# A change to a kernel

A Trainium2 kernel in raw Bass. Each change is traced through the code before it is run; then its result is given, and at the end why.

## The inputs

From the reference program:

~~~python
D_MODEL = 1024
BATCH = 1
SEQ = 512
DEPTH = 1
DEC_BATCH = 8
DEC_SEQ = 8
PAST_LEN = 4096
PAGE_SIZE = 128
POOL_WIDTH = D_MODEL // 2
POOL_WINDOWS = (2, 4, 8, 16)
N_POOL_GROUPS = len(POOL_WINDOWS)
POOL_GROUP = POOL_WIDTH // N_POOL_GROUPS
POOL_HIST = max(POOL_WINDOWS) - 1
N_HEADS = 8
HEAD_DIM = 64
ATTN_WIDTH = N_HEADS * HEAD_DIM
MOBA_BLOCK = 256
MOBA_TOPK = 3
Q_BLOCK = 128
ATTN_SCALE = HEAD_DIM ** -0.5
MIX_IN = POOL_WIDTH + 3 * ATTN_WIDTH
MIX_WIDTH = POOL_WIDTH + ATTN_WIDTH
N_GROUPS = 4
EXPERTS_PER_GROUP = 8
N_EXPERTS = N_GROUPS * EXPERTS_PER_GROUP
EXPERT_TOPK = 2
D_FF_EXPERT = D_MODEL // 2
ROW_BLOCK = 128
EPS = 1e-6
kernel_name = 'hymba_pool_moba_hmoe_step'
_drawn_inputs = setup_inputs
def setup_inputs(seed: int = 0) -> dict:
    key = jax.random.key(seed)
    ks = jax.random.split(key, 32)
    f32 = jnp.float32
    D = D_MODEL
    n_pages = PAST_LEN // PAGE_SIZE
    n_used = DEC_BATCH * n_pages
    n_phys = n_used + max(1, n_used // 4)
    def nrm(k, shape, scale):
        return jax.random.normal(k, shape, f32) * scale
    return {
        'x_prompt': nrm(ks[0], (BATCH, SEQ, D), 1.0),
        'x_sample': nrm(ks[1], (DEC_BATCH, DEC_SEQ, D), 1.0),
        'cache_k': nrm(ks[2], (DEPTH, n_phys, PAGE_SIZE, N_HEADS, HEAD_DIM), 1.0),
        'cache_v': nrm(ks[3], (DEPTH, n_phys, PAGE_SIZE, N_HEADS, HEAD_DIM), 1.0),
        'state_pool': nrm(ks[4], (DEPTH, DEC_BATCH, POOL_HIST, POOL_WIDTH), 1.0),
        'page_table': jax.random.permutation(ks[5], n_phys)[:n_used].reshape(DEC_BATCH, n_pages).astype(jnp.int32),
        'c_prompt': nrm(ks[6], (BATCH, D), 1.0),
        'c_sample': nrm(ks[7], (DEC_BATCH, D), 1.0),
        'w_ada': nrm(ks[8], (DEPTH, D, 6 * D), 0.5 * D ** -0.5),
        'b_ada': nrm(ks[9], (DEPTH, 6 * D), 0.01),
        'g_attn_norm': 1.0 + nrm(ks[10], (DEPTH, D), 0.02),
        'w_in': nrm(ks[11], (DEPTH, D, MIX_IN), D ** -0.5),
        'g_q': 1.0 + nrm(ks[12], (DEPTH, HEAD_DIM), 0.02),
        'g_k': 1.0 + nrm(ks[13], (DEPTH, HEAD_DIM), 0.02),
        'w_pool': nrm(ks[14], (DEPTH, N_POOL_GROUPS, POOL_GROUP, POOL_GROUP), POOL_GROUP ** -0.5),
        'pool_scale': 1.0 + nrm(ks[15], (DEPTH, POOL_WIDTH), 0.02),
        'w_out': nrm(ks[16], (DEPTH, MIX_WIDTH, D), MIX_WIDTH ** -0.5),
        'g_ffn_norm': 1.0 + nrm(ks[17], (DEPTH, D), 0.02),
        'w_group': nrm(ks[18], (DEPTH, D, N_GROUPS), D ** -0.5),
        'b_group': nrm(ks[19], (DEPTH, N_GROUPS), 0.01),
        'w_expert': nrm(ks[20], (DEPTH, D, N_EXPERTS), D ** -0.5),
        'b_expert': nrm(ks[21], (DEPTH, N_EXPERTS), 0.01),
        'w_gate': nrm(ks[22], (DEPTH, N_EXPERTS, D, D_FF_EXPERT), D ** -0.5),
        'w_up': nrm(ks[23], (DEPTH, N_EXPERTS, D, D_FF_EXPERT), D ** -0.5),
        'w_down': nrm(ks[24], (DEPTH, N_EXPERTS, D_FF_EXPERT, D), D_FF_EXPERT ** -0.5),
    }
def setup_inputs(seed=0):
    import zlib
    import numpy as np
    out = dict(_drawn_inputs(seed))
    spreads = {}
    factors = {'cache_v': 3.164,
     'b_ada': 3.716,
     'g_attn_norm': 2.992,
     'g_q': 8.0,
     'g_k': 2.809,
     'pool_scale': 8.0,
     'g_ffn_norm': 5.665,
     'b_group': 8.0,
     'b_expert': 31.433}
    for name, (base, spread) in spreads.items():
        noise = np.random.default_rng([zlib.crc32(name.encode()), seed]).standard_normal(out[name].shape)
        drawn = base * np.exp(spread * noise) if base else spread * noise
        out[name] = jnp.asarray(drawn.astype(out[name].dtype))
    for name, factor in factors.items():
        out[name] = (out[name] * factor).astype(out[name].dtype)
    return out
~~~

## The kernel

This version passes the check below. Parts that the changes do not touch are left out, as marked.

~~~python
import concourse.bass as bass
from concourse import mybir
from contextlib import ExitStack
import numpy as np
D = 1024
NP, NB, NQ = 512, 8, 8
NS = NB * NQ
NT = NP + NS
KT = D // 128
NSEQ = 1 + NB
PW, AW, HD, NH = 512, 512, 64, 8
HIST = 15
PAST, PAGE, BLK, TOPK = 4096, 128, 256, 3
# ... lines 14 to 25 left out
U = 4096
US = HIST + NQ
# ... lines 28 to 38 left out
def build_kernel(nc, d, o):
# ... lines 40 to 43 left out
    with ctx:
        def sb(name, shape, dt=f32):
            return ctx.enter_context(nc.sbuf_tensor(name, shape, dt))
        def sem(name):
            return ctx.enter_context(nc.semaphore(name))
        ring = sb("ring", [128, 6 * U])
        wbuf = sb("wbuf", [128, U])
        xP = wbuf[:, :].rearrange("p (k t) -> p k t", k=KT)
# ... lines 52 to 55 left out
        hP, hS = sb("hP", [128, KT, NP]), sb("hS", [128, KT, NS])
        mP, mS = hP, hS
        qP, kP = sb("qP", [128, 4, NP]), sb("kP", [128, 4, NP])
        vP = sb("vP", [128, NP // 128, AW])
        qS, kS = sb("qS", [128, 4, NS]), sb("kS", [128, 4, NS])
        vS = sb("vS", [128, AW])
        modT = sb("modT", [128, 6 * KT, NSEQ])
        big = sb("big", [128, PAST + 128 + 33 * 64])
        L = big[:, 0:PAST + 128]
# ... lines 65 to 70 left out
        cst = sb("cst", [128, CW])
        C = {n: cst[:, a:a + w] for n, (a, w) in CL.items()}
# ... lines 73 to 79 stand in the diff
        g1, g2 = gcols[:, 0:KT], gcols[:, KT:2 * KT]
        gq, gk = gcols[:, 2 * KT:2 * KT + 1], gcols[:, 2 * KT + 1:2 * KT + 2]
# ... lines 82 to 90 left out
        qst = part[:, 0:256].rearrange("p (s j c) -> p s j c", s=2, j=4)
        wrt = uxr[:, 1536:1536 + KT * 64].rearrange("p (k n) -> p k n", k=KT)
# ... lines 93 to 98 stand in the diff
        win1, win2 = (vP[:, :, :].rearrange("p a b -> p (a b)")[:, i * UW:(i + 1) * UW] for i in range(2))
# ... lines 100 to 108 left out
        B = [ctx.enter_context(nc.psum_tensor(f"bank{i}", [128, 512], f32)) for i in range(8)]
        h2d = nc.dram_tensor("h2d", (2 * NT, 512), f32, kind="Internal").ap()
        y2 = nc.dram_tensor("y2", (4 * NT, 512), f32, kind="Internal").ap()
        s = {n: sem(n) for n in (
            "small", "x_in", "filled", "wpool_in", "zeroed", "silu", "ada_part", "ada_copied", "ada_cols",
# ... lines 114 to 120 stand in the diff
            "routeS", "routeS_copied", "route_scoresS", "h_scaled2", "h2_ready", "h2_turn",
# ... lines 122 to 125 left out
        slot_full = [sem(f"slot_full{i}") for i in range(6)]
# ... lines 127 to 130 left out
        e_full = [[sem(f"e_full{p}{i}") for i in range(3)] for p in range(2)]
        slot = [ring[:, i * U:(i + 1) * U].rearrange("p (k n) -> p k n", k=KT) for i in range(6)]
        win_slot = (4, 5, 2, 3)
# ... lines 134 to 142 left out
        wo = [ring[:, i * U:(i + 1) * U].rearrange("p (k n) -> p k n", k=4) for i in (4, 3)]
        eslot = [[ring[:, i * U:(i + 1) * U] for i in three] for three in ((1, 2, 0), (5, 3, 4))]
        def chain(eng, sm, start=0):
            n = [0]
            def then(ins):
                n[0] += 1
                ins.then_inc(sm, 1)
                eng.wait_ge(sm, start + n[0])
# ... lines 151 to 222 left out
        def sp_pages(ap):
            return nc.values_load_multi_w_load_instructions(
# ... lines 225 to 235 stand in the diff
        def _(sp):
            sp.sem_inc(s["kv_used"], KVS)
            sp.dma_start(cT.rearrange("p (k s) -> p k s", s=NSEQ), d["cT"].rearrange("(k p) s -> p k s", p=128)).then_inc(s["small"], 16)
# ... lines 239 to 243 left out
            w_ada, w_in = d["w_ada"], d["w_in"]
# ... lines 245 to 263 left out
            def pair_loads(pr):
                for y in range(4 * NCH):
# ... lines 266 to 282 left out
                    if x == 21:
                        sp.wait_ge(s["tails_staged"], 5)
                        sp.dma_start(o["poolS"], tails).then_inc(s["stored"], 16)
# ... lines 286 to 304 stand in the diff
            wg, wu, wd = d["w_gate"], d["w_up"], d["w_down"]
            def load_expert(e, p, blk=None):
                for i, w in enumerate((wg, wu, wd)):
                    if blk is not None:
# ... lines 309 to 325 stand in the diff
            sp.wait_ge(s["count_ready"], 1)
# ... lines 327 to 475 left out
        pieces = [(qS[:, :, :].rearrange("p j t -> p (j t)"), 0), (kS[:, :, :].rearrange("p j t -> p (j t)"), 1)]
        pieces += [(qP[:, m, :], 0) for m in range(4)] + [(kP[:, m, :], 1) for m in range(4)]
# ... lines 478 to 498 stand in the diff
            act.wait_ge(s["zeroed"], 3)
            act.activation(scT[:, 0:KT * NSEQ], cT, ACT.Silu).then_inc(s["silu"], 1)
# ... lines 501 to 508 left out
            def head_square(i):
                x = pieces[i][0]
                act.activation(hsq[i][:, 0:x.shape[1]], x, ACT.Square).then_inc(s["hsq"], 1)
            def head_root(i):
                w = pieces[i][0].shape[1]
# ... lines 514 to 528 stand in the diff
                act.wait_ge(s["o_sum"], pr + 1)
# ... lines 530 to 564 left out
                act.activation(On, B[4][:, 0:256], ACT.Copy, scale=rinv).then_inc(s["o_scaled"], 1)
                act.wait_ge(s["oT"], pr + 1)
                act.sem_inc(s["settle"], 1)
                oT = B[2][:, 256:512].rearrange("p (s j c) -> p j s c", s=2, c=32)
                for h in range(2):
# ... lines 570 to 575 stand in the diff
                    for h in range(2):
                        act.activation(late_parts[h], B[7][:, 256 * h:256 * h + 256], ACT.Copy).then_inc(s["ada_copied"], 1)
# ... lines 578 to 588 stand in the diff
                        head_square(i)
                if x - 1 in ypool_at:
                    g = ypool_at[x - 1]
                    act.wait_ge(s["ypool"], g + 1)
                    act.activation(mP[:, g, :], B[5 + g % 2][:, :], ACT.Copy, scale=pscale[:, g:g + 1])
                    act.activation(mS[:, g, :], B[7 - 4 * (g % 2)][:, 0:NS], ACT.Copy, scale=pscale[:, g:g + 1])\
                        .then_inc(s["ypool_out"], 1)
                if x - 1 in z_at:
                    i, m = z_at[x - 1]
                    act.wait_ge(s["zP"], 4 * i + m + 1)
                    if (i, m) == (3, 0):
                        act.wait_ge(s["normed"], 6)
                    dst = (uX[:, m, HIST:HIST + NP], qP[:, m, :], kP[:, m, :], vP[:, m, :])[i]
# ... lines 602 to 609 stand in the diff
# ... lines 610 to 612 left out
# ... lines 613 to 620 stand in the diff
                        turned_out_p(x - 2)
                    if x % 2 == 0 and 0 <= x // 2 - 2 < 16:
                        e = x // 2 - 2
                        j, i = pairs[e]
                        act.wait_ge(s["p_valued"], e + 1)
                        act.activation(mP[:, 4 + j, 128 * i:128 * i + 128], B[3][:, 128:256], ACT.Copy).then_inc(s["p_stored"], 1)
                    if x % 2 == 0 and x // 2 < 16:
                        e = x // 2
                        w = 128 * (pairs[e][1] + 1)
                        for h in range(2):
                            z = 6 * (e % 2) + h
                            act.wait_ge(s["p_neg"], 2 * e + h + 1)
                            act.activation(plog[e % 2][h][:, 0:w], plog[e % 2][h][:, 0:w], ACT.Exp, bias=pst[:, z:z + 1],
                                           accum_out=pst[:, z + 2:z + 3]).then_inc(s["p_exp"], 1)
                if g in square2_at:
                    m = square2_at[g]
                    act.wait_ge(s["res1"], KT + m + 1)
                    if m >= 2:
                        act.wait_ge(s["sq_summed"], m - 1)
                    act.activation(sqt[m % 2], xP[:, m, :], ACT.Square).then_inc(s["squared2"], 1)
# ... lines 641 to 648 stand in the diff
            act.wait_ge(s["res1S"], 2)
            act.wait_ge(s["stored"], 5 * 16)
# ... lines 651 to 672 left out
# ... lines 673 to 678 stand in the diff
            act.activation(XT[0], B[0][:, :], ACT.Copy).then_inc(s["xT_ready"], 1)
# ... lines 680 to 695 left out
        def _(dve):
# ... lines 697 to 700 left out
            def ada_add(u, bank):
                dve.wait_ge(s["ada_cols"], u + 1)
                dve.tensor_tensor(modT[:, 4 * u:4 * u + 4, :], bank[:, 0:4 * NSEQ].rearrange("p (c s) -> p c s", s=NSEQ),
                                  bcol[:, 4 * u:4 * u + 4].unsqueeze(2).to_broadcast([128, 4, NSEQ]), ALU.add)\
                    .then_inc(s["ada_done"], 1)
            for u in range(4):
                ada_add(u, B[2 + u % 2])
            dve.wait_ge(s["ada_done"], 6)
# ... lines 709 to 734 stand in the diff
            nb = C["newbias"].rearrange("p (b t) -> p b t", b=NB // 2)
            def dve_pair(pr, point):
# ... lines 737 to 744 left out
                def new_keys():
                    dve.wait_ge(s["new_scored"], pr + 1)
                    dve.wait_ge(s["newT"], pr + 1)
                    dve.tensor_tensor_reduce(L[:, PAST:PAST + NS], B[3][:, 0:NS], nb[:, ds(pr, 1), :].rearrange("p a t -> p (a t)"),
                                             1.0, FLOOR, ALU.add, ALU.max, nmax).then_inc(s["new_out"], 1)
# ... lines 750 to 758 stand in the diff
# ... lines 759 to 805 left out
            def beside(x):
                if x in cols_at:
                    ada_add(4 + cols_at[x], B[7])
                if x in pool_at:
# ... lines 810 to 820 stand in the diff
                    for h in range(2):
                        lgt, z = plog[e % 2][h][:, 0:w], 6 * (e % 2) + h
                        if x % 2 == 0:
# ... lines 824 to 828 left out
                            dve.wait_ge(s["p_logits"], 2 * e + h + 1)
                            dve.tensor_reduce(pst[:, z:z + 1], lgt, AX.X, ALU.max, negate=True).then_inc(s["p_neg"], 1)
                        else:
                            dve.wait_ge(s["p_exp"], 2 * e + h + 1)
# ... lines 833 to 847 stand in the diff
                    dve.scalar_tensor_tensor(xP[:, m, :], B[5 + m % 2][:, :], modT[:, 2 * KT + m, 0:1], xP[:, m, :],
                                             ALU.mult, ALU.add).then_inc(s["res1"], 1)
                if g in sum2_at:
# ... lines 851 to 854 left out
                    else:
# ... lines 856 to 861 stand in the diff
# ... lines 862 to 864 left out
                if g in (124, 125):
# ... lines 866 to 868 left out
# ... lines 869 to 877 stand in the diff
# ... lines 878 to 1000 left out
            dve.tensor_tensor(blks[:, :, 2, :].rearrange("p (t k) b -> p t k b", k=2),
# ... lines 1002 to 1007 stand in the diff
# ... lines 1008 to 1028 left out
            def join_sample(f, bank, need):
# ... lines 1030 to 1032 left out
                then(dve.tensor_tensor(
                    add, bank.rearrange("p k (b q) -> p k b q", b=NB),
# ... lines 1035 to 1040 stand in the diff
                    dve.wait_ge(s["c_turned"], 2 * c + h + 1)
                    dve.scalar_tensor_tensor(xP[:, k, :], join_bank[c][h][:, :], modT[:, 5 * KT + k, 0:1], xP[:, k, :],
# ... lines 1043 to 1048 left out
            for t in range(TT):
                if t < TT - 1:
                    combine(t + 1)
                for f in range(2):
                    dve.wait_ge(s["c_turned"], NJ + 2 * t + f + 1)
                    bank = B[2 * (t % 2) + f]
# ... lines 1055 to 1063 left out
        def _(pe):
            pe.sem_inc(s["ada_done"], 2)
# ... lines 1066 to 1069 left out
            pe.sem_inc(s["newT"], 1)
            pe.sem_inc(s["o_sum"], 1)
            pe.sem_inc(s["o_scaled"], 1)
            pe.sem_inc(s["oT_out"], 1)
# ... lines 1074 to 1077 left out
            def ada_part(bank, w):
                for k in range(KT):
                    j = k % 4
                    last = pe.matmul(bank[32 * j:32 * j + 32, :], scT[:, NSEQ * k:NSEQ * k + 32], w[:, k, :], start=k < 4, stop=k >= 4)
                last.then_inc(s["ada_part"], 1)
# ... lines 1083 to 1095 left out
            def pool_tile(m, bank, k):
                return pe.matmul(bank[:, :], slot[4][:, k, 128 * m:128 * m + 128], hP[:, k, :], start=k == 0, stop=k == KT - 1)
            pe.wait_ge(s["h_scaled"], 1)
            pe.wait_ge(slot_full[4], 16)
            for k in range(KT):
# ... lines 1101 to 1122 stand in the diff
                if i in (5, 8, 9):
                    pe.wait_ge(s["hroot"], 8 if i > 5 else 4)
                if i in (4, 7):
# ... lines 1126 to 1143 stand in the diff
                            last = pe.matmul(B[3][32 * j:32 * j + 32, 0:NS], qst[:, i, j, :], kS[:, j, :], start=i == 0, stop=i == 1)
                    last.then_inc(s["new_scored"], 1)
# ... lines 1146 to 1151 stand in the diff
                    for i in range(2):
# ... lines 1153 to 1198 left out
                last.then_inc(s["o_sum"], 1)
                pe.wait_ge(s["o_scaled"], pr + 2)
                pe.transpose(B[2][:, 256:384], On[:, 0:128], C["ident"])
# ... lines 1202 to 1207 stand in the diff
                    for i in range(4):
                        last = pe.matmul(B[7][:, NSEQ * i:NSEQ * (i + 1)], late_parts[i // 2][:, 128 * (i % 2):128 * (i % 2) + 128],
                                         C["sel"], start=True, stop=True)
                    last.then_inc(s["ada_cols"], 1)
                if x in late_at:
# ... lines 1213 to 1215 left out
                    if j == 0:
                        pe.wait_ge(s["zP_out"], 1)
                    if j == 4:
                        pe.wait_ge(s["hroot"], 6)
                    if j == 6:
# ... lines 1221 to 1228 stand in the diff
                    g = ypool_at[x]
                    if g == 0:
# ... lines 1231 to 1237 stand in the diff
                    pe.matmul(B[7 - 4 * (g % 2)][:, 0:NS], wpool[:, g, :], uxs[:, g, :, HIST:US], start=True, stop=True)\
                        .then_inc(s["ypool"], 1)
                if x in z_at:
                    i, m = z_at[x]
                    if m == 0 and i:
                        pe.wait_ge(s["zP_out"], 4 * i)
# ... lines 1244 to 1248 left out
                    for k in range(KT):
# ... lines 1250 to 1252 left out
                        else:
# ... lines 1254 to 1262 stand in the diff
                pe.wait_ge(s["p_prob"], f + 1)
                if f:
                    pe.wait_ge(s["p_turned_out"], f)
                for t in range(i + 1):
# ... lines 1267 to 1274 stand in the diff
                        e = x // 2 - 2
                        j, i = pairs[e]
                        pe.wait_ge(s["p_turned_out"], 2 * e + 2)
                        pe.wait_ge(s["new_out"], g // 32 + 1)
# ... lines 1279 to 1286 left out
                    if x % 2 == 0 and x // 2 < 16:
                        e = x // 2
                        j, i = pairs[e]
# ... lines 1290 to 1314 stand in the diff
                    pe.wait_ge(s["res1"], KT + max(m - 1, 0))
# ... lines 1316 to 1325 left out
                if g == 123:
# ... lines 1327 to 1329 left out
                                      start=k == 0, stop=False)
# ... lines 1331 to 1338 stand in the diff
                    last = pe.matmul(B[7][64 * h:64 * h + 64, :], mS[:, k, :], wo[1][:, k - 4, 512 * h:512 * h + 512],
# ... lines 1340 to 1377 left out
            pe.wait_ge(s["hot"], 1)
# ... lines 1379 to 1384 stand in the diff
                        last = pe.matmul(bank[64 * h:64 * h + 64, 0:MAXBLK], rows[:, x, :], blks[:, x, c, :],
                                         start=x == 0, stop=x == 2 * TT - 1)
# ... lines 1387 to 1392 stand in the diff
            list_sum(B[3], 2).then_inc(s["weights_summed"], 1)
            def turn_rows(p):
                for c in range(4):
                    last = pe.transpose(B[0][:, 128 * c:128 * c + 128], Xg[p][:, 128 * c:128 * c + 128], C["ident"])
                last.then_inc(s["x_turned"], 1)
            pe.wait_ge(gathered[0], 16)
            turn_rows(0)
            def pe_expert(i, p):
                xv = XT[p].rearrange("q (c h r) -> q c h r", c=4, h=2)
                pe.wait_ge(s["xT_ready"], 2 * i + p + 1)
                for w in range(2):
                    pe.wait_ge(e_full[p][w], 16 * i + 16)
# ... lines 1405 to 1509 left out
    gq, gk = (_np.concatenate([a[n][0], a[n][0]])[:, None] for n in ("g_q", "g_k"))
# ... lines 1511 to 1519 left out
        "w_ada": units(a["w_ada"][0]), "w_in": units(a["w_in"][0]), "w_out": tiles(a["w_out"][0].reshape(2, 512, D)), "w_pool": a["w_pool"][0],
# ... lines 1521 to 1539 left out
~~~

## The check

Each version is built for the chip and then run in the instruction-level simulator with its race detector on. The run must end, and the outputs must be finite and agree with the reference within bounds. A version can fail by a data race, a semaphore race, a deadlock, NaN or inf, wrong values, a read of memory that it has not written, or a refusal by the build. The simulator fills memory that was never written with NaN and refuses most reads of bytes that still belong to an earlier tile.

## Change 1, to the kernel above

~~~diff
--- before.py
+++ after.py
@@ -73,7 +73,7 @@
         ones = sb("ones", [128, 128])
         cT = big[:, 6150:6150 + KT * NSEQ]
         tblS = sb("tblS", [128, 2, MAXBLK + 3], u32)
-        scT = tblS[:, :, :].rearrange("p h b -> p (h b)")[:, 0:96].bitcast(f32)
+        scT = sb("scT", [128, 96])
         part = sb("part", [128, 512])
         coef = part[:, 256:256 + KT * NSEQ].rearrange("p (k s) -> p k s", s=NSEQ)
         gcols = sb("gcols", [128, 2 * KT + 2 + 4 + 6 * KT])
@@ -93,6 +93,7 @@
         brt = uxr[:, 2048:2084]
         zr, halves = uxr[:, 2176:2176 + NT], uxr[:, 2176 + NT:2212 + NT]
         late_parts = [part[:, 256:512], mS[:, 0:4, :].rearrange("p k t -> p (k t)")]
+        last_parts = [hP[:, 5, 256 * h:256 * h + 256] for h in range(2)]
         wpool = hP[:, 4, :].rearrange("p (g n) -> p g n", g=4)
         hist = big[:, 5640:5640 + 4 * NB * HIST].rearrange("p (g b t) -> p g b t", g=4, b=NB)
         tails = vP[:, :, :].rearrange("p a b -> p (a b)")[:, 2 * UW:2 * UW + 4 * NSEQ * HIST]
@@ -114,7 +115,7 @@
             "ada_done", "squared", "sums", "rooted", "h_scaled", "h_ready", "zP", "zS", "zS_copied", "zS_turned", "zP_out", "zS_out",
             "placed", "tails_staged", "hsq", "hsum", "hroot", "normed", "pooled", "ypool", "ypool_out",
             "q_staged", "new_scored", "new_out", "kv_used", "s_out", "g_summed", "exp_bias", "probs", "turned", "turned_out",
-            "newT", "newT_out", "o_sum", "rinv_ready", "o_scaled", "oT", "oT_out", "x_back",
+            "newT", "newT_out", "o_sum", "rinv_ready", "o_scaled", "oT", "oT_out", "x_back", "xP_back",
             "p_scores", "p_logits", "p_neg", "p_exp", "p_prob", "p_turned", "p_turned_out", "p_out", "p_valued", "p_stored",
             "wo_full0", "wo_full1", "mixP", "mixS", "mixS_copied", "mixS_turned", "res1", "res1S", "squared2",
             "sq_summed", "sums2", "rooted2", "rms_spread", "rms_out", "sqS_done", "sumS_ready", "sumS_out", "rootS", "h2S_ready",
@@ -225,11 +226,11 @@
                 ap, engines=(mybir.EngineType.SP,), min_val=0, max_val=d["v"].shape[0] - 1,
                 skip_runtime_bounds_check_because="a page table names pages of the pool")[1]
         uxs = uX[:, :, HIST + NP:UW].rearrange("p g (b t) -> p g b t", b=NB)
-        late_load = (10, 19, 26, 28, 35, 37, 44, 55)
-        late_slot = (4, 4, 5, 4, 5, 4, 5, 5)
-        late_nth = (2, 3, 2, 4, 3, 5, 4, 5)
-        late_before = (0, 1, 0, 2, 3, 4, 5, 7)
-        late_at = {13: 0, 22: 1, 29: 2, 31: 3, 38: 4, 40: 5, 49: 6, 57: 7}
+        late_load = (10, 19, 24, 28, 37, 41)
+        late_slot = (4, 4, 5, 4, 5, 4)
+        late_nth = (2, 3, 2, 4, 3, 5)
+        late_before = (0, 1, 0, 2, 3, 4)
+        late_at = {14: 0, 23: 1, 28: 2, 32: 3, 41: 4, 45: 5}
         cols_at = {g + 1: j for g, j in late_at.items()}
         block = ctx.enter_context(nc.Block())
         @block.sync
@@ -286,19 +287,19 @@
                     if x == 66:
                         sp.wait_ge(s["normed"], 10)
                         sp.dma_start(ring[:, 4 * U:5 * U], d["w_out"][0]).then_inc(s["wo_full0"], 16)
-                    if x == 67:
-                        sp.dma_start(wbuf[:, :], d["xP"]).then_inc(s["x_back"], 16)
-                    if x == 69:
+                    if x == 68:
+                        sp.dma_start(wbuf[:, :], d["xP"]).then_inc(s["xP_back"], 16)
+                    if x == 74:
                         sp.wait_ge(s["ypool_out"], 4)
                         sp.dma_start(uxr[:, NT:NT + KT * NS], d["xS"]).then_inc(s["x_back"], 16)
                         sp.dma_start(uxr[:, 1536:1536 + KT * 64], d["w_route"]).then_inc(s["x_back"], 16)
                         sp.dma_start(brt, d["b_route"]).then_inc(s["x_back"], 16)
-                    if x == 72:
+                    if x == 84:
                         sp.dma_start(o["kT"].rearrange("(j p) t -> p j t", p=128)[:, :, 0:NP], kP[:, :, :]).then_inc(s["stored"], 16)
-                    if x == 75:
+                    if x == 88:
                         sp.wait_ge(s["zP_out"], 16)
                         sp.dma_start(o["v"][0:NP, :].rearrange("(r p) n -> p r n", p=128), vP[:, :, :]).then_inc(s["stored"], 16)
-                    if x == 80:
+                    if x == 96:
                         sp.dma_start(ring[:, 3 * U:4 * U], d["w_out"][1]).then_inc(s["wo_full1"], 16)
             for pr in range(NB // 2):
                 pair_loads(pr)
@@ -309,17 +310,21 @@
                         sp.wait_ge(s[("gate_done", "gate_up", "down")[i]], blk + 1)
                     sp.dma_start(eslot[p][i], w[ds(e, 1), :, :].rearrange("a q n -> (a q) n")).then_inc(e_full[p][i], 16)
             sp.wait_ge(s["p_stored"], 16)
-            sp.dma_start(eslot[1][0], wg[1]).then_inc(e_full[1][0], 16)
+            sp.dma_start(ring[:, 5 * U:6 * U], w_ada[10]).then_inc(slot_full[5], 16)
             for i, w in enumerate((wg, wu, wd)):
                 sp.wait_ge(s["kv_used"], 2 * NCH * NB + 2 * i + 2)
                 sp.dma_start(eslot[0][i], w[0]).then_inc(e_full[0][i], 16)
             sp.wait_ge(s["mixP"], 2 * KT)
             sp.wait_ge(s["mixS"], 1)
-            sp.dma_start(eslot[1][1], wu[1]).then_inc(e_full[1][1], 16)
+            sp.dma_start(ring[:, 3 * U:4 * U], w_ada[11]).then_inc(slot_full[3], 16)
             sp.dma_start(eslot[1][2], wd[1]).then_inc(e_full[1][2], 16)
             sp.wait_ge(s["zeroed"], 5)
             sp.dma_start(y2.rearrange("(p j) n -> p j n", p=128), zeros.unsqueeze(1).to_broadcast([128, 4 * NT // 128, 512]))\
                 .then_inc(s["filled"], 16)
+            sp.wait_ge(s["ada_part"], 11)
+            sp.dma_start(eslot[1][0], wg[1]).then_inc(e_full[1][0], 16)
+            sp.wait_ge(s["ada_part"], 12)
+            sp.dma_start(eslot[1][1], wu[1]).then_inc(e_full[1][1], 16)
             with sp.Fori(1, NE // 2 - 1) as i:
                 for p in range(2):
                     load_expert(2 * i + p, p, 2 * i + p - 2)
@@ -478,21 +483,31 @@
         hsq = [vP[:, 0, 0:256], vP[:, 1, 0:256]] + [vP[:, m, :] for m in range(4)]
         hsq += [ring[:, 4 * U + 512 * m:4 * U + 512 * (m + 1)] for m in range(4)]
         hrt = [vP[:, 2, 0:256], vP[:, 3, 0:256]] + hsq[2:]
-        square_at = {30: (2, 3), 34: (4, 5), 42: (6, 7), 44: (8, 9)}
-        sum_at = {32: (2, 3), 36: (4, 5), 46: (6, 7), 48: (8, 9)}
-        root_at = {33: (2, 3), 37: (4, 5), 47: (6, 7), 49: (8, 9)}
-        norm_at = {40: 2, 41: 3, 42: 4, 43: 5, 56: 6, 57: 7, 58: 8, 59: 9}
+        square_at = {28: (2, 3), 32: (4, 5), 46: (6, 7), 48: (8, 9)}
+        sum_at = {30: (2, 3), 34: (4, 5), 50: (6, 7), 52: (8, 9)}
+        root_at = {31: (2, 3), 35: (4, 5), 51: (6, 7), 53: (8, 9)}
+        norm_at = {38: 2, 39: 3, 40: 4, 41: 5, 55: 6, 56: 7, 57: 8, 58: 9}
         hbank = [B[3], B[2], B[5], B[3], B[7], B[3], B[5], B[7], B[5], B[3]]
         pool_at = {16: 0, 18: 1, 20: 2, 24: 3}
         pairs = [(j, i) for j in range(4) for i in range(4)]
         zbank = [B[6], B[5], B[6], B[5]]
-        z_at = {1: (0, 2), 4: (0, 3), 7: (1, 0), 11: (1, 1), 15: (1, 2), 20: (1, 3), 27: (2, 0), 34: (2, 1),
-                36: (2, 2), 39: (2, 3), 44: (3, 0), 50: (3, 1), 53: (3, 2), 55: (3, 3)}
-        ypool_at = {59: 0, 60: 1, 61: 2, 62: 3}
-        lower_at = {71: 0, 75: 1, 79: 2, 83: 3, 87: 4, 91: 5, 95: 6, 99: 7}
-        mix_at = {101: 0, 104: 1, 107: 2, 111: 3, 113: 4, 115: 5, 117: 6, 119: 7}
-        square2_at = {g + 1: m for g, m in mix_at.items()}
-        sum2_at = {103: 0, 106: 1, 109: 2, 113: 3, 115: 4, 117: 5, 119: 6, 120: 7}
+        z_at = {1: (0, 2), 3: (0, 3), 6: (1, 0), 11: (1, 1), 15: (1, 2), 17: (1, 3), 26: (2, 0), 35: (2, 1),
+                37: (2, 2), 39: (2, 3), 47: (3, 0), 55: (3, 1), 58: (3, 2), 59: (3, 3)}
+        ypool_at = {63: 0, 64: 1, 65: 2, 66: 3}
+        step_at = {g: x for x, g in enumerate((68, 69, 70, 71, 72, 73, 74, 75, 76, 77, 78, 80, 81, 82, 83, 84, 86, 87, 88, 89, 90,
+                                               91, 92, 93, 95, 96, 97, 99, 100, 101, 102, 103, 104, 105, 106))}
+        lower_at = {73: (0,), 75: (1,), 77: (2,), 79: (3, 4), 96: (5,), 99: (6,), 103: (7,)}
+        mix_at = {107: (0,), 109: (1,), 110: (2,), 111: (3, 4), 113: (5,), 116: (6,), 119: (7,)}
+        square2_at = {108: 0, 110: 1, 111: 2, 112: 3, 113: 4, 114: 5, 117: 6, 120: 7}
+        sum2_at = {110: 0, 112: 1, 113: 2, 114: 3, 115: 4, 116: 5, 118: 6, 120: 7}
+        def scored_by(g):
+            return 2 * sum(1 for h, x in step_at.items() if h <= g and x % 2 == 0 and x < 32)
+        def valued_by(g):
+            return sum(1 for h, x in step_at.items() if h <= g and x % 2 == 0 and x >= 4)
+        def lowered_by(g):
+            return sum(len(ms) for h, ms in lower_at.items() if h <= g)
+        def head_sums_by(g):
+            return 2 + 2 * sum(1 for h in sum_at if h <= g)
         @block.scalar
         def _(act):
             act.wait_ge(s["small"], 64)
@@ -514,15 +529,12 @@
                 act.wait_ge(s["hsum"], i + 1)
                 act.activation(hrt[i][:, 0:w], hbank[i][:, 0:w], ACT.Sqrt, scale=1.0 / HD, bias=C["eps"])\
                     .then_inc(s["hroot"], 1)
+            act.wait_ge(s["zS_out"], 1)
+            head_square(0)
+            head_root(0)
             act.wait_ge(s["zS_out"], 4)
+            head_square(1)
             act.wait_ge(s["placed"], 4)
-            head_square(0)
-            head_square(1)
-            head_root(0)
-            head_root(1)
-            act.wait_ge(s["normed"], 2)
-            act.dma_start(o["kT"].rearrange("(j p) t -> p j t", p=128)[:, :, NP:NT], kS[:, :, :]).then_inc(s["stored"], 16)
-            act.dma_start(o["v"][NP:NT, :], vS[0:NS, :]).then_inc(s["stored"], 16)
             act.wait_ge(s["zP"], 2)
             act.activation(uX[:, 1, HIST:HIST + NP], B[4][:, :], ACT.Copy).then_inc(s["zP_out"], 1)
             def act_pair(pr, point):
@@ -570,6 +582,12 @@
                     act.activation(mS[64 * h:64 * h + 64, 4:8, 2 * NQ * pr:2 * NQ * (pr + 1)].rearrange("p j (s q) -> p j s q", s=2),
                                    oT[64 * h:64 * h + 64, :, :, NQ * h:NQ * h + NQ], ACT.Copy).then_inc(s["oT_out"], 1)
             def projected_out(x):
+                if x == 0:
+                    head_root(1)
+                if x == 4:
+                    act.wait_ge(s["normed"], 2)
+                    act.dma_start(o["kT"].rearrange("(j p) t -> p j t", p=128)[:, :, NP:NT], kS[:, :, :]).then_inc(s["stored"], 16)
+                    act.dma_start(o["v"][NP:NT, :], vS[0:NS, :]).then_inc(s["stored"], 16)
                 if x in late_at:
                     j = late_at[x]
                     act.wait_ge(s["ada_part"], 5 + j)
@@ -578,11 +596,11 @@
                 for i in root_at.get(x, ()):
                     head_root(i)
                 if x in square_at:
-                    if x == 30:
+                    if 2 in square_at[x]:
                         act.wait_ge(s["pooled"], 4)
                         act.wait_ge(s["stored"], 3 * 16)
                         act.wait_ge(s["zP_out"], 8)
-                    if x == 42:
+                    if 6 in square_at[x]:
                         act.wait_ge(s["ada_part"], 4 + 6)
                         act.wait_ge(s["zP_out"], 12)
                     for i in square_at[x]:
@@ -602,8 +620,6 @@
                     act.activation(dst, zbank[m][:, :], ACT.Copy).then_inc(s["zP_out"], 1)
                     if (i, m) == (3, 3):
                         act.dma_start(wpool, d["w_pool"].rearrange("g p n -> p g n")).then_inc(s["wpool_in"], 16)
-            for pr in range(2):
-                act_pair(pr, projected_out)
             def turned_out_p(f):
                 e, h = divmod(f, 2)
                 i = pairs[e][1]
@@ -613,8 +629,8 @@
                 act.activation(pPT[e % 2][h][:, 0:i + 1, :], B[7][:, 0:128 * (i + 1)].rearrange("p (t q) -> p t q", q=128),
                                ACT.Copy).then_inc(s["p_turned_out"], 1)
             def prompt_out(g):
-                x = g - 64
-                if x <= 34:
+                if g in step_at:
+                    x = step_at[g]
                     if x % 2 == 0 and 0 <= x // 2 - 1 < 16:
                         turned_out_p(x - 2)
                     if x % 2 and 0 <= x // 2 - 1 < 16:
@@ -641,8 +657,11 @@
                 if g == 122:
                     act.wait_ge(s["sums2"], 1)
                     act.activation(rms2[:, :], B[2][:, 0:4], ACT.Sqrt, scale=1.0 / D, bias=C["eps"]).then_inc(s["rooted2"], 1)
-            for pr in range(2, 4):
-                act_pair(pr, prompt_out)
+            def beside(g):
+                projected_out(g)
+                prompt_out(g)
+            for pr in range(4):
+                act_pair(pr, beside)
             act.activation(rms2[:, 0:1], rms2[:, 1:2], ACT.Sqrt)
             act.wait_ge(s["mixS"], 1)
             act.activation(zoS, B[7][:, :], ACT.Copy).then_inc(s["mixS_copied"], 1)
@@ -673,6 +692,10 @@
             act.activation(gexp, gexp, ACT.Exp).then_inc(s["g_exp"], 1)
             act.wait_ge(s["g_exp_in"], 2)
             act.activation(eex, edif, ACT.Exp).then_inc(s["g_exp"], 1)
+            for j, halves_ in ((6, late_parts), (7, last_parts)):
+                act.wait_ge(s["ada_part"], 5 + j)
+                for h in range(2):
+                    act.activation(halves_[h], (B[6], B[2])[j - 6][:, 256 * h:256 * h + 256], ACT.Copy).then_inc(s["ada_copied"], 1)
             act.wait_ge(s["count_ready"], 1)
             n_pair = act.value_load(nint[0:1, 0:1], min_val=NE // 2, max_val=MAXBLK // 2)
             act.wait_ge(s["x_turned"], 1)
@@ -709,26 +732,26 @@
             norm_coef(dve, then, g1, 1)
             norm_scale(dve, then, s["h_scaled"], rstd[:, 0:NP], rstd[:, NP:NT], 0)
             dve.wait_ge(s["h_scaled"], 1 + KT)
-            for n_ in range(2):
+            then(dve.tensor_scalar(gq, gq, HD ** -0.5, None, ALU.mult))
+            then(dve.memset(qst, 0.0))
+            then(dve.memset(L[:, PAST:PAST + 128], 0.0))
+            def z_copied(n_):
                 dve.wait_ge(s["zS"], n_ + 1)
                 dve.tensor_copy(zst[n_], B[5 + n_][:, :]).then_inc(s["zS_copied"], 1)
-            dve.tensor_copy(vS[0:NS, :], B[6][0:NS, :]).then_inc(s["zS_out"], 1)
-            for n_, dst in enumerate((qS, kS)):
+            def z_turned(n_):
                 dve.wait_ge(s["zS_turned"], n_ + 1)
-                zt = B[n_][:, :].rearrange("p (c h t) -> p c h t", c=4, h=2)
-                if n_ == 0:
-                    dve.tensor_copy(uxs[:, :, :, HIST:US], zt[:, :, 0, :].rearrange("p c (b q) -> p c b q", b=NB))\
-                        .then_inc(s["zS_out"], 1)
-                dve.tensor_copy(dst[:, :, :], zt[:, :, 1, :]).then_inc(s["zS_out"], 1)
-            then(dve.tensor_scalar(gq, gq, HD ** -0.5, None, ALU.mult))
+                return B[n_][:, :].rearrange("p (c h t) -> p c h t", c=4, h=2)
+            z_copied(0)
+            zt = z_turned(0)
+            dve.tensor_copy(qS[:, :, :], zt[:, :, 1, :]).then_inc(s["zS_out"], 1)
+            dve.tensor_copy(uxs[:, :, :, HIST:US], zt[:, :, 0, :].rearrange("p c (b q) -> p c b q", b=NB)).then_inc(s["zS_out"], 1)
             def head_norm(i):
                 x, which = pieces[i]
                 r = hrt[i][:, 0:x.shape[1]]
                 dve.wait_ge(s["hroot"], i + 1)
                 then(dve.reciprocal(r, r))
                 dve.scalar_tensor_tensor(x, x, (gq, gk)[which], r, ALU.mult, ALU.mult).then_inc(s["normed"], 1)
-            then(dve.memset(qst, 0.0))
-            then(dve.memset(L[:, PAST:PAST + 128], 0.0))
+            dve.wait_ge(s["zS_out"], 1)
             head_norm(0)
             dve.wait_ge(s["normed"], 1)
             PER = 10
@@ -750,9 +773,14 @@
                 if pr:
                     new_keys()
                 else:
-                    head_norm(1)
+                    z_copied(1)
+                    dve.tensor_copy(vS[0:NS, :], B[6][0:NS, :]).then_inc(s["zS_out"], 1)
+                    dve.tensor_copy(kS[:, :, :], z_turned(1)[:, :, 1, :]).then_inc(s["zS_out"], 1)
                 dve.wait_ge(s["turned"], 8 * pr + 1)
                 for c in range(NCH):
+                    if c == 1 and pr == 0:
+                        dve.wait_ge(s["zS_out"], 4)
+                        head_norm(1)
                     if c == 2 and pr == 0:
                         new_keys()
                     point(32 * pr + 2 * c)
@@ -810,11 +838,11 @@
                     pooling(pool_at[x])
                 if x in norm_at:
                     head_norm(norm_at[x])
-            for pr in range(2):
-                dve_pair(pr, beside)
             def prompt_softmax(g):
-                x = g - 64
-                if x < 32:
+                if step_at.get(g, 32) < 32:
+                    x = step_at[g]
+                    if x == 0:
+                        dve.wait_ge(s["ada_done"], 2 + 4 + 6)
                     e = x // 2
                     j, i = pairs[e]
                     w = 128 * (i + 1)
@@ -833,15 +861,13 @@
                             dve.reciprocal(pst[:, z + 4:z + 5], pst[:, z + 2:z + 3]).then_inc(s["p_out"], 1)
                             dve.wait_ge(s["p_out"], 2 * e + h + 1)
                             dve.tensor_scalar(lgt, lgt, pst[:, z + 4:z + 5], None, ALU.mult).then_inc(s["p_prob"], 1)
-                if g in lower_at:
-                    m = lower_at[g]
+                for m in lower_at.get(g, ()):
                     if m == 0:
-                        dve.wait_ge(s["x_back"], 64)
+                        dve.wait_ge(s["xP_back"], 16)
                     dve.wait_ge(s["mixP"], m + 1)
-                    dve.scalar_tensor_tensor(xP[:, m, :], B[5][:, :], modT[:, 2 * KT + m, 0:1], xP[:, m, :],
+                    dve.scalar_tensor_tensor(xP[:, m, :], B[5 + m % 2][:, :], modT[:, 2 * KT + m, 0:1], xP[:, m, :],
                                              ALU.mult, ALU.add).then_inc(s["res1"], 1)
-                if g in mix_at:
-                    m = mix_at[g]
+                for m in mix_at.get(g, ()):
                     dve.wait_ge(s["mixP"], KT + m + 1)
                     if m == 0:
                         dve.wait_ge(s["res1"], KT)
@@ -856,6 +882,7 @@
                         dve.wait_ge(s["sq_summed"], m)
                         dve.tensor_tensor(sqa, sqa, sqt[m % 2], ALU.add).then_inc(s["sq_summed"], 1)
                 if g == 118:
+                    dve.wait_ge(s["x_back"], 48)
                     norm_coef(dve, then, g2, 4)
                 if g == 122:
                     dve.wait_ge(s["rooted2"], 1)
@@ -869,9 +896,11 @@
                     for k in range(4 * (g - 124), 4 * (g - 123)):
                         dve.scalar_tensor_tensor(hP[:, k, :], xP[:, k, :], coef[:, k, 0:1], B[5][:, :],
                                                  ALU.mult, ALU.mult).then_inc(s["h_scaled2"], 1)
-            dve.wait_ge(s["ada_done"], 14)
-            for pr in range(2, 4):
-                dve_pair(pr, prompt_softmax)
+            def both(g):
+                beside(g)
+                prompt_softmax(g)
+            for pr in range(4):
+                dve_pair(pr, both)
             then(dve.tensor_tensor(halves, C["ident"][:, 0:36], C["ident"][:, 64:100], ALU.add))
             dve.wait_ge(s["mixS_turned"], 1)
             zt = B[3][:, :].rearrange("p (c h b q) -> p c h b q", c=4, h=2, b=NB)
@@ -1002,6 +1031,8 @@
                               blks[:, :, 0, :].rearrange("p (t k) b -> p t k b", k=2),
                               wts[:, :, :].rearrange("p k t -> p t k").unsqueeze(3).to_broadcast([128, TT, 2, MAXBLK]),
                               ALU.mult).then_inc(s["weights_listed"], 1)
+            ada_add(4 + 6, B[6])
+            ada_add(4 + 7, B[2])
             dve.wait_ge(s["weights_summed"], 1)
             then(dve.tensor_copy(wtab, B[3][:, 0:MAXBLK]))
             n_last = dve.value_load(nint[0:1, 3 + NOV:4 + NOV], min_val=NE // 2 - 1, max_val=MAXBLK // 2 - 1)
@@ -1035,6 +1066,7 @@
                     modT[:, 5 * KT + 4 * f:5 * KT + 4 * f + 4, 1:NSEQ].unsqueeze(3).to_broadcast([128, 4, NB, NQ]), ALU.mult))
                 dve.tensor_tensor(xS[:, 4 * f:4 * f + 4, :], xS[:, 4 * f:4 * f + 4, :],
                                   part[:, 0:4 * NS].rearrange("p (k t) -> p k t", k=4), ALU.add).then_inc(s["final"], 1)
+            dve.wait_ge(s["ada_done"], 14)
             for c in range(4):
                 for h in range(2):
                     k = 4 * h + c
@@ -1101,22 +1133,24 @@
                 pe.wait_ge(s["h_ready"], k + 1)
                 last = pool_tile(0, B[7], k)
             last.then_inc(s["zP"], 1)
-            for n, units in enumerate(((0, 1), (3, 2))):
-                for i in units:
-                    pe.wait_ge(slot_full[win_slot[i]], 16 if i < 2 else 32)
-                for k in range(KT):
-                    for h, i in enumerate(units):
+            def sample_z(n, ks):
+                for k in ks:
+                    for h, i in enumerate(((0, 1), (3, 2))[n]):
                         last = pe.matmul(B[5 + n][64 * h:64 * h + 64, :], hS[:, k, :], slot[win_slot[i]][:, k, :],
                                          start=k == 0, stop=k == KT - 1)
-                last.then_inc(s["zS"], 1)
-            for n in range(2):
+                return last
+            def turn_z(n):
                 pe.wait_ge(s["zS_copied"], n + 1)
                 for c in range(4):
                     last = pe.transpose(B[n][:, 128 * c:128 * c + 128], zst[n][:, 128 * c:128 * c + 128], C["ident"])
                 last.then_inc(s["zS_turned"], 1)
-            for k in range(2):
-                pool_tile(1, B[4], k)
-            pe.wait_ge(s["zS_out"], 4)
+            pe.wait_ge(slot_full[5], 16)
+            sample_z(0, range(KT)).then_inc(s["zS"], 1)
+            pe.wait_ge(slot_full[2], 32)
+            pe.wait_ge(slot_full[3], 32)
+            sample_z(1, range(3))
+            turn_z(0)
+            sample_z(1, range(3, 7))
             def head_sum(i):
                 w = pieces[i][0].shape[1]
                 pe.wait_ge(s["hsq"], i + 1)
@@ -1126,18 +1160,19 @@
                     pe.wait_ge(s["ada_done"], 2 + 4 + (4 if i == 4 else 6))
                 pe.matmul(hbank[i][:, 0:w], C["heads"], hsq[i][:, 0:w], start=True, stop=True).then_inc(s["hsum"], 1)
             head_sum(0)
-            for k in range(2, 4):
+            sample_z(1, (7,)).then_inc(s["zS"], 1)
+            for k in range(4):
                 pool_tile(1, B[4], k)
-            head_sum(1)
+            turn_z(1)
             for k in range(4, KT):
                 last = pool_tile(1, B[4], k)
             last.then_inc(s["zP"], 1)
             def pe_pair(pr, point):
                 pe.wait_ge(s["q_staged"], pr + 1)
-                if pr == 2:
-                    pe.wait_ge(s["hroot"], 10)
-                if pr == 3:
-                    pe.wait_ge(s["p_stored"], 14)
+                if pr:
+                    pe.wait_ge(s["hroot"], head_sums_by(32 * pr - 1))
+                if valued_by(32 * pr - 1):
+                    pe.wait_ge(s["p_stored"], valued_by(32 * pr - 1))
                 def new_scores():
                     for j in range(4):
                         for i in range(2):
@@ -1146,6 +1181,8 @@
                 if pr:
                     new_scores()
                 for c in range(NCH):
+                    if c == 1 and pr == 0:
+                        pe.wait_ge(s["zS_out"], 4)
                     if c == 2 and pr == 0:
                         pe.wait_ge(s["normed"], 2)
                         new_scores()
@@ -1202,6 +1239,8 @@
                 pe.transpose(B[2][:, 368:496], On[:, 128:256], C["ident"]).then_inc(s["oT"], 1)
             pe.wait_ge(s["h_ready"], KT)
             def project(x):
+                if x == 0:
+                    head_sum(1)
                 if x in cols_at:
                     j = cols_at[x]
                     pe.wait_ge(s["ada_copied"], 4 + 2 * j + 2)
@@ -1221,8 +1260,8 @@
                         pe.wait_ge(s["hroot"], 8)
                     ada_part(B[7], slot[late_slot[j]])
                 if x in sum_at:
-                    pe.wait_ge(s["zP_out"], 8 if x < 46 else 12)
-                    pe.wait_ge(s["new_out"], 2)
+                    pe.wait_ge(s["zP_out"], 8 if sum_at[x][0] < 6 else 12)
+                    pe.wait_ge(s["new_out"], x // 32 + 1)
                     for i in sum_at[x]:
                         head_sum(i)
                 if x in ypool_at:
@@ -1231,7 +1270,8 @@
                         pe.wait_ge(s["pooled"], 4)
                         pe.wait_ge(s["zP_out"], 16)
                         pe.wait_ge(s["wpool_in"], 16)
-                        pe.wait_ge(s["ada_done"], 2 + 4 + 8)
+                        pe.wait_ge(s["ada_done"], 2 + 4 + 6)
+                        pe.wait_ge(s["hroot"], 10)
                     if g >= 2:
                         pe.wait_ge(s["ypool_out"], g - 1)
                     pe.matmul(B[5 + g % 2][:, :], wpool[:, g, :], uX[:, g, HIST:HIST + NP], start=True, stop=True)
@@ -1254,9 +1294,6 @@
                             last = pe.matmul(zbank[m][:, :], hP[:, k, 128 * m:128 * m + 128], zw[:, k, :],
                                              start=k == 0, stop=k == KT - 1)
                     last.then_inc(s["zP"], 1)
-            for pr in range(2):
-                pe_pair(pr, project)
-            pe.wait_ge(s["ypool_out"], 4)
             def turn_p(f):
                 e, h = divmod(f, 2)
                 i = pairs[e][1]
@@ -1267,8 +1304,8 @@
                     last = pe.transpose(B[7][:, 128 * t:128 * t + 128], plog[e % 2][h][:, 128 * t:128 * t + 128], C["ident"])
                 last.then_inc(s["p_turned"], 1)
             def prompt_part(g):
-                x = g - 64
-                if x <= 34:
+                if g in step_at:
+                    x = step_at[g]
                     if 0 <= x // 2 - 1 < 16:
                         turn_p(x - 2)
                     if x % 2 == 0 and 0 <= x // 2 - 2 < 16:
@@ -1290,25 +1327,24 @@
                         if e == 0:
                             pe.wait_ge(s["normed"], 10)
                             pe.wait_ge(s["zP_out"], 16)
+                            pe.wait_ge(s["ypool_out"], 4)
                         else:
                             pe.wait_ge(s["p_logits"], 2 * e)
-                        if g - 1 in lower_at:
-                            pe.wait_ge(s["res1"], lower_at[g - 1] + 1)
+                        if lowered_by(g - 1):
+                            pe.wait_ge(s["res1"], lowered_by(g - 1))
                         for h in range(2):
                             pe.matmul(B[5 + h][:, 0:128 * (i + 1)], qP[64 * h:64 * h + 64, j, 128 * i:128 * i + 128],
                                       kP[64 * h:64 * h + 64, j, 0:128 * (i + 1)], start=True, stop=True).then_inc(s["p_scores"], 1)
-                if g in lower_at:
-                    m = lower_at[g]
+                for m in lower_at.get(g, ()):
                     if m == 0:
                         pe.wait_ge(s["wo_full0"], 16)
-                    pe.wait_ge(s["p_logits"], min(2 * (x // 2) + 2, 32))
-                    if x > 31:
-                        pe.wait_ge(s["res1"], m)
+                    pe.wait_ge(s["p_logits"], scored_by(g))
+                    if m > 1:
+                        pe.wait_ge(s["res1"], m - 1)
                     for k in range(4):
-                        last = pe.matmul(B[5][:, :], wo[0][:, k, 128 * m:128 * m + 128], mP[:, k, :], start=k == 0, stop=k == 3)
+                        last = pe.matmul(B[5 + m % 2][:, :], wo[0][:, k, 128 * m:128 * m + 128], mP[:, k, :], start=k == 0, stop=k == 3)
                     last.then_inc(s["mixP"], 1)
-                if g in mix_at:
-                    m = mix_at[g]
+                for m in mix_at.get(g, ()):
                     if m == 0:
                         pe.wait_ge(s["p_stored"], 16)
                         pe.wait_ge(s["wo_full1"], 16)
@@ -1331,8 +1367,11 @@
                     pe.wait_ge(s["rms_spread"], 1)
                     pe.wait_ge(s["res1"], 2 * KT)
                     pe.matmul(B[5][:, :], ones[:, :], spread, start=True, stop=True).then_inc(s["rms_out"], 1)
-            for pr in range(2, 4):
-                pe_pair(pr, prompt_part)
+            def pe_beside(g):
+                project(g)
+                prompt_part(g)
+            for pr in range(4):
+                pe_pair(pr, pe_beside)
             pe.wait_ge(s["oT_out"], 9)
             for k in range(4, KT):
                 for h in range(2):
@@ -1379,6 +1418,17 @@
             pe.matmul(B[7][:, 0:32 * TT], ones[:, :], cnt[:, 0:TT, :].rearrange("p t e -> p (t e)"), start=True, stop=False)
             pe.matmul(B[7][:, 0:32 * TT], C["before"], hotm.rearrange("p t e -> p (t e)"), start=False, stop=True)
             pe.matmul(B[7][:, 32 * TT:32 * TT + 32], ones[:, :], cnt[:, TT, :], start=True, stop=True).then_inc(s["ranked"], 1)
+            def last_columns(j, bank, halves_):
+                pe.wait_ge(s["ada_copied"], 4 + 2 * j + 2)
+                for i in range(4):
+                    last = pe.matmul(bank[:, NSEQ * i:NSEQ * (i + 1)], halves_[i // 2][:, 128 * (i % 2):128 * (i % 2) + 128],
+                                     C["sel"], start=True, stop=True)
+                last.then_inc(s["ada_cols"], 1)
+            pe.wait_ge(slot_full[5], 16 * 4)
+            ada_part(B[6], slot[5])
+            pe.wait_ge(slot_full[3], 16 * 3)
+            ada_part(B[2], slot[3])
+            last_columns(6, B[6], late_parts)
             def list_sum(bank, c):
                 for x in range(2 * TT):
                     for h in range(2):
@@ -1387,6 +1437,7 @@
                 return last
             pe.wait_ge(s["listed"], 1)
             list_sum(B[5], 1).then_inc(s["lists_summed"], 1)
+            last_columns(7, B[2], last_parts)
             pe.wait_ge(s["count_ready"], 1)
             n_last = pe.value_load(nint[0:1, 3 + NOV:4 + NOV], min_val=NE // 2 - 1, max_val=MAXBLK // 2 - 1)
             pe.wait_ge(s["weights_listed"], 1)
~~~

### Trace

1. Hunks in order.
- `scT` becomes its own 96-column SBUF tensor. `last_parts` views `hP[:, 5, :]`. Semaphore `xP_back` is added.
- Late ada loads drop from 8 to 6, with new points. Store and reload indices in `pair_loads` move.
- `w_ada[10]` goes to ring 5 and `w_ada[11]` to ring 3 after attention. Expert loads follow `ada_part` 11 and 12.
- Square, sum, root, norm, z and ypool points move. `step_at` and the list-valued `lower_at`/`mix_at` are added.
- ACT: `head_root(1)` and the sample stores move into point callbacks. Late part copies are added.
- DVE: the `zS_out` order changes, `head_norm(1)` goes to c==1, `x_back` is split, and `ada_add` 10 and 11 come late.
- PE: `sample_z` and `turn_z` are interleaved, `head_sum(1)` moves to `project(0)`, waits are recomputed, lowering alternates B5/B6, `last_columns` is added, and every pair runs both callbacks.

2. `scT` and space. It costs 384 bytes per partition. Allocations are left out, so the total cannot be formed. ACT writes `scT[:, 0:72]` with Silu. `ada_part` reads up to 9·7+32 = 95, so columns 72..94 need a fill. ACT first waits `zeroed` 3, which suggests it; the writer is in left-out lines and refers to the name `scT`.

3. Late slots. Slot 4 fills: window is 1, then 2, 3, 4, 5 for j=0, 1, 3, 5. Slot 5: window 1, then 2, 3 for j=2, 4, and `w_ada[10]` is 4, matching `slot_full[5], 16 * 4`. Slot 3 had 32, so `w_ada[11]` gives 48, matching `16 * 3`. The ring 5 load waits `p_stored` 16. The ring 3 load waits `mixP` 16 and `mixS` 1, after every `wo[1]` read. `eslot[1][0]` (ring 5) waits `ada_part` 11 and `eslot[1][1]` (ring 3) waits 12. These close.

4. `ada_done`. PE seeds 2, four early units give 6, and six late ones give 12. The step at x==0 waits 12 and uses `modT` up to unit 9 afterwards. Units 10 and 11 are columns 40..47, read only at `5 * KT`. The sample join in `join_sample` reads them after `dve.wait_ge(s["ada_done"], 14)`: only its definition stands before that wait. The prompt join has the same explicit wait.

5. Startup order. `zS_out` is now qS, uxs, vS, kS. Does `z_at[1]` (m=2, B6) overwrite B6 before vS is copied? PE's `zS_out` 4 wait stands only at c==1. At `project(0)`, however, `head_sum(1)` waits `hsq` 2. ACT raises that only after `act.wait_ge(s["zS_out"], 4)`. B6 is therefore free at x=1. `sample_z(1, ...)` leaves a B6 group open while `turn_z(0)` writes B0 and `head_sum(0)` writes B3. The Trainium skill's PSUM page confines a group's clear to its own bank, so the sum survives.

6. Startup cycle. DVE c==1 needs `hroot` 2, from ACT `projected_out(0)`, from `hsum` 2, from PE `project(0)`, from `hsq` 2, from kS. DVE copies kS before its chunk loop. PE waits `normed` 2 at c==2 and ACT at x=4. No cycle shows. `hrt[1]` is flat vP 1536..1791 and `tails` is 1422..1961. The staging waits are left out. ACT waits `normed` 2 at x=4, ahead of the fourth pool output, but the staging itself is undecided.

7. Head sums. Sum at 30: i=2 on B5, i=3 on B3. Sum at 34: i=4 on B7 needs `ada_done` 10; j=3 runs at 32, its columns at 33. Sum at 50: i=7 on B7 needs 12; j=5 runs at 45, its columns at 46. j=4 at 41 waits `hroot` 6, given at 35. `head_sums_by(31)` = 4 and `head_sums_by(63)` = 10, both reached. Squares 6..9 reuse ring 4 after `ada_part` 10. vP is rewritten by z (3,0) after `normed` 6. Closed on the printed waits.

8. Ypool moved from 59..62 to 63..66. Pairs are 32 points long, from `point(32 * pr + 2 * c)`, so x=64 is the first point of pair 2.
- x=63, g=0: writes B5 and B7, behind the `g == 0` waits.
- x=64, g=1: writes B6 and `B[7 - 4 * (g % 2)][:, 0:NS]`, which is B3 columns 0..63.
- x=66, g=3: B6 and B3 again.
The same columns hold the sample scores of the pair: `new_scores()` writes `B[3][32 * j:..., 0:NS]` before pair 2's chunk loop and raises `new_scored` to 3. DVE reads them in `new_keys`: `L[:, PAST:PAST + NS], B[3][:, 0:NS]`, raising `new_out`.

9. What orders the DVE read before the g=1 write? The waits of the block are `pooled`, `zP_out`, `wpool_in`, `ada_done` and `hroot` when g is 0, and `if g >= 2: ... ypool_out`. For g=1 it has none, and the g=0 waits ran in pair 1, before pair 2's scores existed. At 59..62 the old placement lay in pair 1's second half, long after `new_out` 2. The head sums on B3 carry `pe.wait_ge(s["new_out"], x // 32 + 1)`, formerly for x=32, also a first point of a pair. The prompt value product in B3 carries `new_out, g // 32 + 1`. The ypool block has no counterpart.

10. Can another wait supply it? PE entered pair 2 after `q_staged` 3 and `hroot` 10, neither raised by `new_keys`. Part of the PE chunk body is left out, so a wait on DVE's copy of chunk 0 could stand before the point. On DVE the order is `new_keys()`, wait `turned` 17, then `point(64)` before the rest of the chunk. The explicit `new_out` wait at old x=32 suggests that PE may reach a first point before `new_keys` is done. Then the B3 matmul and DVE read share a bank and columns. The Trainium skill on PSUM says simultaneous accesses by two engines to one bank and quadrant raise a collision.

11. Prompt steps. `step_at` lists 35 values for x=0..34. Scores at x=0 wait `ypool_out` 4. Lowering m on B5/B6 waits `p_logits` and `res1` m-1, which frees the bank used at m-2. The next scores wait `lowered_by(g - 1)`. g=79 has m=3, 4, and DVE serves both in order. These close.

12. `last_parts` writes `hP[:, 5, :]` after `g_exp` work, past routing. The h2 transposes that read it are left out. `xP_back` 16 and `x_back` 48 match one and three DMAs.

13. Most counts close. The weak point is ypool g=1 at x=64: B3 is rewritten with no printed order after DVE's `new_keys` read of pair 2. This forecasts a data race, with the left-out PE chunk waits as the main uncertainty.

Verdict before the run: it fails with a data race (chance of passing: 42 in 100).

### Result

The version failed with a data race.

~~~text
PsumBankConflict: PSUM bank conflict (core 0): DVE READ(bank3) and the earlier PE WRITE(bank3) both use PSUM bank 3, partitions 0-31, and nothing orders them: the earlier instruction is PE instruction #1074 and engine DVE is only synchronized with PE instructions through #1068.
Prior Instruction I-7579 :  PE Matmult out=[dt.float32@bank3_set:[[512, 128], [1, 64]]] in=[dt.float32@uxr_set+1253:[[2844, 128], [23, 8], [1, 8]], dt.float32@hP_set+2176:[[4096, 128], [1, 128]]] start_tensor_calc=True stop_tensor_calc=True tile_size=(128, 128) tile_position=(0, 0)  update:S[ypool]++1
Current Instruction I-5441 : DVE TENSOR_TENSOR_REDUCE_ADD_MAX wait:S[newT]>=3 out=[dt.float32@big_set+4096:[[6336, 128], [1, 64]], dt.float32@st_set:[[8, 128], [1, 1]]] in=[dt.float32@bank3_set:[[512, 128], [1, 64]], dt.float32@cst_set+1305:[[1623, 128], [1, 64]], -300000000000000000000000000000000000000, 1] isa_opcode=174 verify=True op_name=TENSOR_TENSOR_REDUCE_ADD_MAX rd1_en=True subdim=0 shape=CustomDveShape.TTSS imm2=0.0 row=1 perf_max=0 stateful=False 
~~~

## Trying a fix

Steps 8 and 9 of the trace found it: PE Matmult I-7579 (#1074, raising `ypool`) is g=1 at x=64 into bank3, and DVE I-5441 is pair 2's `new_keys`, synchronized with PE only through #1068.

~~~diff
--- before.py
+++ after.py
@@ -1275,4 +1275,6 @@
                     if g >= 2:
                         pe.wait_ge(s["ypool_out"], g - 1)
+                    if g % 2:
+                        pe.wait_ge(s["new_out"], x // 32 + 1)
                     pe.matmul(B[5 + g % 2][:, :], wpool[:, g, :], uX[:, g, HIST:HIST + NP], start=True, stop=True)
                     pe.matmul(B[7 - 4 * (g % 2)][:, 0:NS], wpool[:, g, :], uxs[:, g, :, HIST:US], start=True, stop=True)\
~~~

At x=64 and x=66 the wait is `new_out` 3, which DVE raises in pair 2's `new_keys`. That needs only `new_scored` 3 and `newT` 3; PE raises the first before its chunk loop, and the old head sum waited alike at x=32, so no cycle is likely. The bank is then free for g=1. What remains is a second fault behind this one: B7 held by g=0 across the pair boundary, the new lowering order, or `last_parts`. Chance of passing: 77 in 100.

The patched version failed with a data race.

~~~text
PsumBankConflict: PSUM bank conflict (core 0): PE WRITE(bank2) and the earlier DVE READ(bank2) both use PSUM bank 2, partitions 0-31, and nothing orders them: the earlier instruction is DVE instruction #535 and engine PE is only synchronized with DVE instructions through #533. Two engines may not access one 2048-byte PSUM bank within the same 32-partition quadrant at the same time, reads included and whether or not their bytes overlap (here partitions 0-127 on DVE and 0-63 on PE): the bank is one single-ported RAM per partition and the hardware does not arbitrate. On trn2 the NEFF runs to completion and NRT reports TRAINIUM_NC_ERROR_TYPE_PSUM_COLLISION (NRT_EXEC_COMPLETED_WITH_ERR, code 1004), a colliding read can return corrupted data and a colliding Activation or DVE write is mostly dropped; measured for every pairing of a PE write, an Activation read or write and a DVE read or write in one block, clean across quadrants and across banks. Order the two with a semaphore wait, or put them on different banks. (neuron-cc's scheduler fences such pairs, in a pass concourse does not run; T
~~~

### A second try, on top of the first

The first fault is gone; another that it hid now shows, in bank 2. DVE #535 reads it on partitions 0-127, and the later PE write covers partitions 0-63, with DVE known only through #533. The numbers fit the new tail: `weights_listed` is #533, then `ada_add(4 + 6, B[6])` #534 and `ada_add(4 + 7, B[2])` #535. PE waits `weights_listed`, sums into B3, turns rows into B0 and enters `pe_expert`, whose left-out gate or up products of 64 rows likely write B2. No printed PE wait covers either read. The change moved units 10 and 11 there. PE must wait `ada_done` 14, seeds 2 plus twelve units, which covers B6 also. After the `weights_summed` sum, one wait stands before all expert writes. The message is cut after the neuron-cc note.

~~~diff
--- before.py
+++ after.py
@@ -1445,4 +1445,5 @@
             pe.wait_ge(s["weights_listed"], 1)
             list_sum(B[3], 2).then_inc(s["weights_summed"], 1)
+            pe.wait_ge(s["ada_done"], 14)
             def turn_rows(p):
                 for c in range(4):
~~~

`ada_add` of unit 11 needs only `ada_cols` 12, which PE raises in `last_columns(7, B[2], last_parts)` before the new wait, and DVE reaches it before waiting `weights_summed`. So `ada_done` reaches 14 with no cycle, and both bank reads precede the expert writes. The count already serves the prompt join. The remaining risk lies after this point: left-out views over `hP` or `part`, the weight slots reloaded behind `ada_part`, and final values. Chance of passing: 80 in 100.

The patched version passed the check.

The pass confirms that with both waits no reported conflict remains; the run of the first patch no longer reported the bank 3 fault. The patched version was not run on a chip. Each wait stands before the write and counts an increment that the protected DVE read itself raises, so both cure. That the PE write came from expert products was a guess at left-out lines. `turn_rows(0)` writes B0 and now waits too; after it would be another place. The B6 read was never reported, so that part is not proven.

## Why change 1 failed

Before the change, g=1 ran at 60. The sums at 32, 36, 46 and 48 had already waited `new_out` 2, and pair 2's scores were not yet issued.

The rule comes from the messages and from the Trainium skill's PSUM page: two engines on one bank and quadrant need an order, whichever bytes they touch. A chip would be harmed: overlap raises a collision, and a PE that runs ahead replaces the scores before they are read (not run).

The second fault follows the same rule, with one addition: a count raised by an earlier instruction of the reader does not cover its later reads. `weights_listed` stands before both late `ada_add` calls. Before the change, units 10 and 11 went through B7 inside the pairs, and PE's ypool block at g=0 waited `ada_done` 2 + 4 + 8, so every such read was over long before the experts. The change lowered that wait to 2 + 4 + 6 and gave PE no new one for the last two units.

The trace in hindsight. Steps 8 to 10 decided the first fault: they named the g=1 write at 64, the `new_keys` read and the missing `new_out` wait. Step 10 left open whether an unprinted chunk wait orders the pair; the message settles that none does. Steps 2, 6 and 12 rested partly on left-out lines; the patched version keeps the lines they discuss, so the check found no fault there. The trace did not find the second fault. Step 4 counted `ada_done` for the readers of `modT` and did not ask what orders PE's later work after the `ada_add` reads of B6 and B2; the run of the first patch showed that nothing did for B2. Step 13 called the ypool write the weak point and so stopped one fault short.

To carry over. When work on a shared PSUM bank moves, across a loop boundary or to a later phase, list which other engines read or write that bank and quadrant around the new point. For each such pair, find a wait before the later access that can pass only after the earlier access has ended. The wait may count the earlier access's own increment or one that is ordered after it.
